# A change to a kernel

A Trainium2 kernel in Tile. Each change is traced through the code before it is run; then its result is given, and at the end why.

## The inputs

From the reference program:

~~~python
D_MODEL = 1024
BATCH = 1
SEQ = 256
DEPTH = 2
CHUNK = 64
N_META = 16
N_A_LAYERS = DEPTH // 2
N_B_LAYERS = DEPTH - N_A_LAYERS
D_RNN = 3 * D_MODEL // 2
N_LRU_BLOCKS = 16
LRU_BLOCK = D_RNN // N_LRU_BLOCKS
LRU_C = 8.0
CONV_A_WIDTH = 4
N_FOX_HEADS = 16
FOX_HEAD_DIM = D_MODEL // N_FOX_HEADS
Q_BLOCK = 128
D_FF = ((8 * D_MODEL // 3 + 255) // 256) * 256
CONV_F_WIDTH = 3
DN_ALPHA = (2 * DEPTH) ** 0.25
DN_BETA = (8 * DEPTH) ** -0.25
LN_EPS = 1e-5
D_FF_2 = 2752
HEAD_DIM = 64
HEAD_SLOTS = 16
NUM_BUCKETS = 32
T5_MAX_EXACT = 16
T5_MAX_DIST = 128
GATHER_Q_BLOCK = 32
RMS_EPS = 1e-6
NEG_INF = -1e30
MLA_HEADS = 8
MLA_NOPE = 64
MLA_ROPE = 32
MLA_V = 64
MLA_Q_LORA = 256
MLA_KV_LORA = 128
ROPE_THETA = 10000.0
NSA_HEADS = 8
NSA_GROUPS = 2
NSA_HPG = NSA_HEADS // NSA_GROUPS
NSA_CMP_LEN = 32
NSA_CMP_STRIDE = 16
NSA_CMP_HID = 256
NSA_SLC_BLOCK = 64
NSA_SLC_TOP = 8
NSA_WINDOW = 512
NSA_FORCED = 1e6
DIL_PAIRS = ((128, 1), (512, 4), (2048, 16))
DIL_HPG = 4
def setup_inputs(seed=0):
    out = dict(first_inputs(seed))
    for name, value in second_inputs(seed + 1).items():
        if name != "x":
            out[name + "_2"] = value
    return out
def setup_inputs(seed=0):
    import zlib
    import numpy as np
    out = dict(_drawn_inputs(seed))
    spreads = {}
    factors = {'a_conv_b': 2.803,
     'a_b_r': 8.0,
     'a_b_i': 8.0,
     'kv_f_b': 3.04,
     'f_conv_b': 6.01,
     'mla_q_norm_g_2': 8.0,
     'mla_kv_norm_g_2': 4.787,
     'mla_qk_g_2': 8.0,
     'nsa_cmp_pe_2': 3.775,
     'nsa_qk_g_2': 8.0,
     'dil_qk_g_2': 8.0,
     'moba_qk_g_2': 8.0}
    for name, (base, spread) in spreads.items():
        noise = np.random.default_rng([zlib.crc32(name.encode()), seed]).standard_normal(out[name].shape)
        drawn = base * np.exp(spread * noise) if base else spread * noise
        out[name] = jnp.asarray(drawn.astype(out[name].dtype))
    for name, factor in factors.items():
        out[name] = (out[name] * factor).astype(out[name].dtype)
    return out
~~~

## The kernel

This version passes the check below. Parts that the changes do not touch are left out, as marked.

~~~python
import math
import concourse.bass as bass
import concourse.tile as tile
from concourse import mybir
F32 = mybir.dt.float32
F32R = mybir.dt.float32r
AF = mybir.ActivationFunctionType
OP = mybir.AluOpType
AX = mybir.AxisListType
PSUM = bass.MemoryType.PSUM
DRAM = bass.MemoryType.DRAM
D = 1024
KC = 8
S = 256
NM = 16
L = S + NM
# ... lines 17 to 21 left out
class Kernel:
    def __init__(self, tc, a, out, dbg=None):
        self.tc, self.nc, self.a, self.out, self.dbg = tc, tc.nc, a, out, dbg
    def tile(self, shape, tag, dt=F32, bufs=None):
        self.n = getattr(self, "n", 0) + 1
        kw = {} if bufs is None else {"bufs": bufs}
        return self.sb.tile(list(shape), dt, tag=tag, name=f"{tag}_{self.n}", **kw)
    def psum(self, tag="s"):
        self.n = getattr(self, "n", 0) + 1
        return self.pp.tile([128, 512], F32, tag=tag, name=f"p{tag}_{self.n}")
# ... lines 32 to 40 left out
    def mm3(self, ps, wh, wl, xh, xl, start, stop):
        mm = self.nc.tensor.matmul
        mm(ps, wh, xh, start=start, stop=False)
        mm(ps, wh, xl, start=False, stop=False)
        mm(ps, wl, xh, start=False, stop=stop)
    def raw(self, src, k, w):
        parts = []
        step = min(k, 2048 // w)
        for k0 in range(0, k, step):
            kn = min(step, k - k0)
            t = self.tile([128, kn, w], "raw")
            rows = src[k0 * 128 : (k0 + kn) * 128]
            if len(src.shape) == 2:
                self.nc.sync.dma_start(t, rows.rearrange("(k p) c -> p k c", p=128))
            else:
                n = src.shape[2]
                for g in range(src.shape[1]):
                    self.nc.sync.dma_start(t[:, :, g * n : g * n + n], rows[:, g, :].rearrange("(k p) c -> p k c", p=128))
            parts.append((k0, kn, t))
        return parts
    def wsplit(self, parts, k, c0, w=128, eng="dve"):
        hi = self.tile([128, k, w], "wh", F32R)
# ... lines 63 to 66 left out
    def gemm_in(self, *args, **kw):
        for _ in self.gemm_steps(*args, **kw):
# ... lines 69 to 89 left out
        ps = self.psum("g")[:, : T + 2]
# ... lines 91 to 99 left out
    def gemm_out(self, W, K, xs, epilogue, load=None, mid=None, before=None, pool=False):
        nk = -(-K // 128)
        groups = [(k0, min(2, nk - k0)) for k0 in range(0, nk, 2)]
        for half in range(2):
            pss = [self.psum("g") for _ in range(4)]
            late = []
            rawt = {}
            for k0, kn in groups:
                if k0 % 4 == 0:
                    r0, r1 = k0 * 128, min(K, (k0 + 4) * 128)
                    nfull = (r1 - r0) // 128
                    t = self.tile([128, 4, 512], "raw")
                    cs = slice(half * 512, half * 512 + 512)
# ... lines 113 to 124 left out
                hi = self.tile([128, kn, 512], "wh", F32R)
# ... lines 126 to 140 left out
                def products(m, k0=k0, kn=kn, hi=hi, lo=lo, last=last):
                    for j in range(kn):
                        k = k0 + j
                        rr = min(128, K - k * 128)
                        xh, xl = xs(k)
                        ms = slice(m * 128, m * 128 + 128)
                        self.mm3(
                            pss[m][:, : xh.shape[-1]], hi[:rr, j, ms], lo[:rr, j, ms], xh, xl, k == 0, k == nk - 1
                        )
                    if last:
                        epilogue(half * 4 + m, pss[m][:, : xh.shape[-1]])
                for m in range(4):
                    if half == k0 == 0 and m == 3 and K == DF2:
                        late.append((products, m))
# ... lines 155 to 168 left out
        ps = self.psum("s")
# ... lines 170 to 175 left out
    def out_norm(self, W, K, xs, hp, T, gcol, bcol, x0, last=False, early=None, late=None, before=None):
        nc = self.nc
        x = self.x[:, :, x0 : x0 + T]
        mm = nc.tensor.matmul
# ... lines 180 to 183 left out
        if last:
            _, _, fh, fl, _ = self.pre
# ... lines 186 to 224 left out
        def mid():
# ... lines 226 to 232 left out
            mm(kp, self.onesD, s1, start=True, stop=True)
# ... lines 234 to 244 left out
        for c in range(5, 8):
            mm(mean, self.onesD, hp[:, c, :], start=c == 5, stop=False)
        mm(mean, self.onesD, st["S1"], start=False, stop=True)
        ms = self.psum("s")[:, :T]
        mm(ms, self.onesD, st["q", 6], start=True, stop=False)
        mm(ms, self.onesD, st["q", 7], start=False, stop=False)
        mm(ms, self.onesD, st["S2"], start=False, stop=True)
# ... lines 252 to 296 left out
    def load_x(self):
# ... lines 298 to 306 left out
        for c in range(KC):
            cs = slice(c * 128, c * 128 + 128)
# ... lines 309 to 316 left out
    def busy(self, n, src=None):
        ps = self.psum("s")
        src = self.onesD if src is None else src
        for _ in range(n):
            self.nc.tensor.matmul(ps[:, 0:128], self.onesD, src, start=True, stop=True)
    def recurrent(self):
# ... lines 323 to 365 left out
        def load_bands(h):
            pieces = [(0, 0, 0, 96, 0), (96, 0, 1, 32, 0), (0, 1, 1, 64, 32), (64, 1, 2, 64, 0), (0, 2, 2, 32, 64), (32, 2, 3, 96, 0)]
            for b, w in zip(bands, (a["a_w_r"], a["a_w_i"])):
# ... lines 369 to 372 left out
        def gates(sb):
# ... lines 374 to 380 left out
            for mc_ in range(3):
                kl = [(0, 1), (0, 1, 2), (1, 2)][mc_]
                nk = len(kl)
                wh = self.tile([128, 2, nk, 128], "wh", F32R)
# ... lines 385 to 390 left out
                for g in range(2):
# ... lines 392 to 396 left out
                    th.append(o)
                mm = m % 6
                if m >= 6:
                    lru(mm)
                sp = sp2[:, m : m + 1]
                nc.scalar.activation(tt[:, mm, :], th[0], AF.Tanh, bias=sp, scale=sp)
                msp = msp2[:, m : m + 1]
                nc.scalar.activation(asum[:, mm, :], th[0], AF.Exp, bias=msp, scale=msp)
                rc = rec[h][:, mm, :]
                nc.vector.scalar_tensor_tensor(rc, th[1], 1.0, rc, op0=OP.add, op1=OP.mult)
                w, t = asum[:, mm, :], tt[:, mm, :]
# ... lines 408 to 417 left out
        W = a["a_w_in"][0]
# ... lines 419 to 425 left out
        after = self.after = self.tile([128, 1], "after", bufs=1)
        held = []
        last = [None]
        GG = 1
        def gate_epi(m, ps):
            held.append((m, ps))
# ... lines 432 to 476 left out
    def conv_ffn(self, layer):
# ... lines 478 to 491 left out
        W = a["f_w_in"][layer]
# ... lines 493 to 508 left out
        for c0 in range(0, DF1, 256):
            w = min(256, DF1 - c0)
            pg = self.raw(W[:, c0 : c0 + w], KC, w)
            pv = self.raw(W[:, DF1 + c0 : DF1 + c0 + w], KC, w)
            for j in range(w // 128):
                ys = []
                for parts, m in ((pg, c0 // 128 + j), (pv, 22 + c0 // 128 + j)):
# ... lines 516 to 522 left out
                    ys.append(conv(m, ps))
# ... lines 524 to 540 left out
    def fox(self):
        nc, a = self.nc, self.a
        W = a["kv_w"]
        kT = self.big(0, [128, 8, L])
        qT = self.big(1, [128, 8, 258])
        V = self.big(2, [128, 2, D])
        VX = self.big(3, [128, 2, D])
        vbd, vM = VX[:64, 0, :], VX[:16, 1, :]
        def k_epi(m, ps):
            nc.scalar.copy(kT[:, m, :], ps)
        def v_epi(i, ps):
# ... lines 552 to 554 left out
            pt = self.psum("s")
            self.transpose(pt[:, 0:128], v[:, 16:144])
            self.transpose(pt[:, 128:256], v[:, 144:272])
            self.transpose(pt[:16, 256:384], v[:, 0:16])
            ms = slice(m * 128, m * 128 + 128)
            nc.vector.tensor_copy(V[:, :, ms], pt[:, 0:256].rearrange("p (a b) -> p a b", a=2))
            nc.vector.tensor_copy(vM[:, ms], pt[:16, 256:384])
        def q_epi(m, ps):
            nc.scalar.activation(qT[:, m, :], ps, AF.Copy, scale=-0.125)
        def vb(g):
            ps = self.psum("s")
            gsl = slice(g * 512, g * 512 + 512)
# ... lines 567 to 572 left out
        def sg_epi(i, ps):
# ... lines 574 to 577 left out
            gated.append((m, y))
# ... lines 579 to 584 left out
        for g in range(2):
            if g == 0:
# ... lines 587 to 615 left out
                cr = self.tile([128, 416], "m4", F32R, bufs=1)
                z = self.tile([128, 416], "p")
                nc.vector.memset(z, 0.0)
                nc.vector.tensor_copy(cr, z)
                eh = self.tile([128, 16], "eh", F32R, bufs=1)
                nc.vector.tensor_copy(eh, ehot)
                for o0, n in ((0, 144), (144, L)):
                    for b in (0, 64):
                        nc.vector.tensor_copy(cr[b : b + 16, o0 : o0 + n], cc[:, :n])
                        nc.vector.tensor_sub(cr[b + 32 : b + 48, o0 : o0 + n], cc[:, :n], cr[b : b + 16, o0 : o0 + n])
# ... lines 626 to 635 left out
            jobs = []
            for c in range(4 * g, 4 * g + 4):
                jobs += self.fox_pair(c, qT, kT, V, vbd, cr, eh, cmask, pmTs[c % 2], O)
            if g == 0:
# ... lines 640 to 643 left out
                self.pipeline(jobs, lambda i: 0 <= i < 8 and next(steps[i // 4], None))
        first = self.fox_first(qT, kT, vM, cc, selL, maskL, O)
# ... lines 646 to 652 left out
        self.pipeline(jobs, fill)
        for _ in sg:
# ... lines 655 to 660 left out
    def fox_first(self, qT, kT, vM, cc, selL, maskL, O):
        nc = self.nc
        qb = self.tile([128, 8, 32], "e")
        qf = qb.rearrange("p c j -> p (c j)")
        nc.vector.memset(qb, 0.0)
        nc.vector.tensor_copy(self.diag(qf[0:64], 0), qT[0:64, :, 0:2])
        nc.vector.tensor_copy(self.diag(qf[64:128], 2), qT[64:128, :, 0:2])
        ps = self.psum("s")
        for c in range(KC):
            nc.tensor.matmul(ps[:32, :16], qb[:, c, :], kT[:, c, 0:16], start=c == 0, stop=False)
        nc.tensor.matmul(ps[:32, :16], selL, cc[:, 0:16], start=False, stop=True)
        yield
        pl = self.tile([32, 16], "e")
        st = self.tile([32, 2], "st")
        self.softmax(pl, ps[:32, :16], maskL, st[:, 0:1], st[:, 1:2])
        nc.vector.tensor_scalar_mul(pl, pl, st[:, 1:2])
        yield
        ps = self.psum("s")
        self.transpose(ps[:16, :32], pl)
        plT = self.tile([16, 32], "e")
        nc.vector.tensor_copy(plT, ps[:16, :32])
        yield
        ps = self.psum("s")
        for c in range(KC):
            nc.tensor.matmul(ps[:, c * 32 : c * 32 + 32], vM[:, c * 128 : c * 128 + 128], plT, start=True, stop=True)
        nc.vector.tensor_copy(O[0:64, :, 0:2], self.diag(ps[0:64, 0:256], 0))
        nc.vector.tensor_copy(O[64:128, :, 0:2], self.diag(ps[64:128, 0:256], 2))
    def fox_pair(self, c, qT, kT, V, vbd, cr, eh, cmask, pmT, O):
# ... lines 689 to 702 stand in the diff
                self.softmax(P[:, sl], ps[:, sl], cmask[:, sl], st[:, 2 * i : 2 * i + 1], st[:, 2 * i + 1 : 2 * i + 2])
                nc.vector.tensor_scalar_mul(P[:, sl], P[:, sl], st[:, 2 * i + 1 : 2 * i + 2])
            nc.gpsimd.tensor_copy(ctx["PM"][:, :, hh, :], P[:, 0:288].rearrange("p (a b) -> p a b", a=2)[:, :, 0:16])
            ctx[hh] = P
        def F(hh):
            P = ctx[hh]
            ps = self.psum("s")
            self.transpose(ps[:, 0:128], P[:, 16:144])
            self.transpose(ps[:, 128:256], P[:, 160:288])
            self.transpose(ps[:, 256:384], P[:, 288:416])
            pt = self.tile([128, 384], "pt")
            nc.scalar.copy(pt, ps[:, :384])
            ctx["pt", hh] = pt
            if hh == 1:
                ps = self.psum("s")
                self.transpose(ps[:64, 0:128], ctx["PM"].rearrange("p a h k -> p (a h k)"))
                for i in range(2):
                    rr = slice(32 * i, 32 * i + 32)
                    nc.vector.tensor_copy(pmT[rr, 128 * i : 128 * i + 128], ps[rr, :128])
# ... lines 722 to 733 stand in the diff
    def diag(ap, off):
        return bass.AP(tensor=ap.tensor, offset=ap.offset + off, ap=[list(ap.ap[0]), [36, 8], [1, 2]])
    def softmax(self, P, ps, mask, mx, rden):
        nc = self.nc
        nc.vector.tensor_tensor_reduce(
            out=P, in0=ps, in1=mask, op0=OP.add, op1=OP.min, scale=1.0, scalar=3.0e38, accum_out=mx
        )
        nc.scalar.activation(P, P, AF.Exp, bias=mx, scale=-1.0, accum_out=rden)
        nc.vector.reciprocal(rden, rden)
    def ada(self, n):
        nc, a = self.nc, self.a
        if n:
            self.ada_late()
        for _ in range(min(n, 72 - self.ada_i)):
            l, b = divmod(self.ada_i // 2, 18)
            k0 = 4 * (self.ada_i % 2)
            self.ada_i += 1
            t = self.tile([128, 4, 512], "raw")
            nc.sync.dma_start(
                t, a["ada_w_2"][l, k0 * 128 : (k0 + 4) * 128, b * 512 : b * 512 + 512].rearrange("(k p) c -> p k c", p=128)
            )
            if k0 == 0:
                self.ada_sum = self.tile([128, 512], "p")
            s = self.ada_sum
            for k in range(4):
# ... lines 759 to 765 left out
            self.late.append((self.ada_i + 1, 18 * l + b, lambda l=l, b=b, s=s: self.ada_sums(l, b, s)))
    def ada_sums(self, l, b, s):
        nc = self.nc
        ps = self.psum("s")
# ... lines 770 to 783 left out
        self.late.append((self.ada_i + 1, 18 * l + b, columns))
# ... lines 785 to 790 left out
    def scales(self, l, n):
# ... lines 792 to 794 left out
        G = self.tile([128, 8], "G")
# ... lines 796 to 800 left out
    def ahead(self, l, f):
# ... lines 802 to 805 left out
        b = sh.unsqueeze(2).to_broadcast([128, KC, 2])
# ... lines 807 to 822 left out
    def ahead_x(self, m):
        G, sh, xh, xl, _ = self.pre
# ... lines 825 to 827 left out
    def modulate(self, G, sh, tags, mixer=False):
# ... lines 829 to 837 left out
        for c0 in range(0, KC, 2):
            t = self.tile([128, 2, S], "p")
            nc.vector.tensor_mul(t, self.X[:, c0 : c0 + 2, :], r.unsqueeze(1).to_broadcast([128, 2, S]))
# ... lines 841 to 851 left out
    def squares(self, m):
        q = self.tile([128, S], "e")
        self.nc.scalar.activation(q, self.X[:, m, :], AF.Square)
        if m == 0 or m > 5:
            self.sq.append(q)
# ... lines 857 to 870 left out
    def swiglu(self, l, f):
# ... lines 872 to 876 left out
        def gs(k):
            rows = 64 if k == 21 else 128
# ... lines 879 to 883 left out
            return hi[:rows, k % 8, :], lo[:rows, k % 8, :]
# ... lines 885 to 890 left out
        def before_norm(k, ps):
            us = [self.tile([128, S], "e") for _ in range(2)]
# ... lines 893 to 912 left out
        W = a["ffn_w_in_2"][l, f]
        for c0 in range(0, DF2, 256):
# ... lines 915 to 917 left out
            for j in range(-(-w // 128)):
                jw = min(128, w - j * 128)
                k = c0 // 128 + j
                if jw == 128:
                    engs = ["pool" if nlin > 1 and (k, i) in ((1, 1), (3, 0)) else "dve" for i in range(2)]
                    ops = [self.wsplit(p, KC, j * 128, eng=e) for p, e in zip((pa, pb), engs)]
                else:
                    hi = self.tile([128, KC, 128], "wh", F32R)
# ... lines 926 to 935 left out
                for hi, lo in ops:
# ... lines 937 to 939 left out
                    ps.append(p)
                if first:
                    closing.append(before_norm(k, ps))
# ... lines 943 to 957 left out
    def gemm_tm(self, *args):
        for _ in self.gemm_tm_steps(*args):
            pass
    def gemm_tm_steps(self, W, k_n, xh, xl, c0, w, epilogue):
        nc = self.nc
        ps = [self.psum("g")[:, :w] for _ in range(2)]
        step = 2
        parts = self.raw(W[:, c0 : c0 + w] if len(W.shape) == 2 else W, k_n, w)
        for k0, kn, t in parts:
            for j0 in range(0, kn, step):
                jn = min(step, kn - j0)
                hi = self.tile([128, jn, w], "wh", F32R)
                lo = self.tile([128, jn, w], "wl", F32R)
                self.split(hi, lo, t[:, j0 : j0 + jn, :])
                for tt in range(2):
                    ts_ = slice(tt * 128, tt * 128 + 128)
# ... lines 974 to 990 left out
    def rsqrt_narrow(self, st):
        nc = self.nc
        v, y, t, u = (self.tile([128, st.shape[-1]], "ns") for _ in range(4))
# ... lines 994 to 1011 left out
    def pipeline(self, jobs, fill=None):
        n = len(jobs)
        for i in range(-2, n + 3):
            for stage, at in ((0, i + 2), (1, i), (2, i - 2), (3, i - 3)):
                if 0 <= at < n and jobs[at][stage]:
                    jobs[at][stage]()
            if fill:
                fill(i)
    def attn_probs(self, ps, b0, b1, gates=None):
        nc = self.nc
        P = self.tile([128, 384], "p")
        st = self.tile([128, 4], "st")
        for i, (sl, b) in enumerate(((slice(0, 128), b0), (slice(128, 384), b1))):
            mx, rd = st[:, 2 * i : 2 * i + 1], st[:, 2 * i + 1 : 2 * i + 2]
            self.softmax(P[:, sl], ps[:, sl], b, mx, rd)
            if gates is None:
                nc.vector.tensor_scalar_mul(P[:, sl], P[:, sl], rd)
            else:
                nc.vector.tensor_scalar(P[:, sl], P[:, sl], rd, gates[i], op0=OP.mult, op1=OP.mult)
        return P
    def flip_probs(self, P):
        return self.flip3(P[:, 0:128], P[:, 128:256], P[:, 256:384])
    def flip3(self, *srcs):
        ps = self.psum("s")
        for i, s in enumerate(srcs):
            self.nc.tensor.transpose(ps[:, i * 128 : i * 128 + 128], s, self.J)
# ... lines 1038 to 1054 stand in the diff
        j = l // 2
        W = a["ev_w_in_2"][j]
        z = [self.big(0, [128, 1720]), self.big(1, [128, 1720])]
        def steps(c0, w):
            def epi(t, ps):
                nc.scalar.copy(z[t][:, c0 : c0 + w], ps)
            return self.gemm_tm_steps(W, KC, xh, xl, c0, w, epi)
        for _ in steps(0, 416):
            pass
        s6 = self.tile([128, 6], "st0")
        st = [s6[:, 0:3], s6[:, 3:6]]
        for t, s in enumerate(st):
            junk = self.tile([128, 256], "e")
            nc.scalar.activation(junk, z[t][:, 0:256], AF.Square, scale=1.0 / 16, accum_out=s[:, 0:1])
            nc.scalar.activation(junk[:, :128], z[t][:, 256:384], AF.Square, scale=128**-0.5, accum_out=s[:, 1:2])
            nc.scalar.activation(junk[:, :32], z[t][:, 384:416], AF.Square, scale=32**-0.5, accum_out=s[:, 2:3])
        self.rsqrt_table(s6)
        i = 0
        for cs in ((1440, 280), (928, 512)):
            for _ in steps(*cs):
                if i == 4:
                    ch, tab = self.mla_low(j, z, st)
                if i == 5:
                    q, kv = self.mla_up(j, ch)
                i += 1
        cmp = self.nsa_compress(j, z)
        kf, spare = self.mla_norm(z, st, q, kv, tab)
        next(cmp)
        rest = steps(416, 512)
        for _ in range(4):
# ... lines 1085 to 1093 left out
        sq, sk = (self.tile([128, 16], "st1") for _ in range(2))
# ... lines 1095 to 1100 left out
        mla = self.mla_jobs(q, kf, kv, o)
        def fill(i):
# ... lines 1103 to 1107 left out
            if i == 0:
                for _ in rest:
# ... lines 1110 to 1122 left out
    def put_o(self, oh, ol, ps):
        o = self.tile([128, S], "e")
        self.nc.vector.tensor_copy(o, ps)
        self.split(oh, ol, o, lo_eng="pool")
# ... lines 1127 to 1144 left out
        ps = [self.psum("s"), self.psum("s")]
# ... lines 1146 to 1160 left out
    def mla_up(self, j, ch):
        nc, a = self.nc, self.a
        q = self.big(3, [128, 2, 768])
        kv = self.big(4, [128, 2, 1024])
        def q_epi(c0, w):
            return lambda t, ps: nc.scalar.copy(q[:, t, c0 : c0 + w], ps)
        def kv_epi(c0, w):
            return lambda t, ps: nc.scalar.copy(kv[:, t, c0 : c0 + w], ps)
# ... lines 1169 to 1172 left out
        return q, kv
    def mla_norm(self, z, st, q, kv, tab):
# ... lines 1175 to 1177 left out
        for t in range(2):
            q3 = q[:, t, :].rearrange("p (h d) -> p h d", d=96)
            kv3 = kv[:, t, :].rearrange("p (h d) -> p h d", d=128)
# ... lines 1181 to 1186 left out
            bc = lambda o, n: s[:, o : o + 8].unsqueeze(2).to_broadcast([128, 8, n])
# ... lines 1188 to 1194 left out
            nc.gpsimd.tensor_copy(k3[:, :, 64:96], kr.to_broadcast([128, 8, 32]))
        return kf, B5[:, 1536:]
    def mla_jobs(self, q, kf, kv, o2):
        nc, a = self.nc, self.a
        mc = self.col_misc
        cm = self.tile([128, 256], "m1", bufs=1)
        nc.sync.dma_start(cm, a["const_causal"])
        jobs = []
        for c in range(4):
            ctx = {}
            def Ts(c=c, ctx=ctx):
                qk = self.tile([96, 2, 2, 256], ("wh", "wl")[c % 2])
                for n, src, perm, gain in (("q", q, self.J, mc[0:96, 9:10]), ("k", kf, self.ident, None)):
                    ps = self.psum("s")
                    for i in range(2):
                        for t in range(2):
                            o = i * 256 + t * 128
                            nc.tensor.transpose(
                                ps[:96, o : o + 128], src[:, t, (2 * c + i) * 96 : (2 * c + i) * 96 + 96], perm
                            )
                    x = qk[:, 0 if n == "q" else 1]
                    xf = x.rearrange("p i n -> p (i n)")
                    if gain is not None:
                        nc.scalar.activation(xf, ps[:96, :], AF.Copy, scale=gain)
                    else:
# ... lines 1220 to 1234 stand in the diff
        return jobs
    def rope(self, out, x, tab, h):
        nc = self.nc
        t1 = self.tile([128, h, 32], "e")
        t2 = self.tile([128, h, 32], "e")
        b = lambda i, sl: tab[:, i, sl].unsqueeze(1).to_broadcast([128, h, sl.stop - sl.start])
        lo, hi, al = slice(0, 16), slice(16, 32), slice(0, 32)
        nc.vector.tensor_mul(t1, x, b(0, al))
        nc.vector.tensor_mul(t2[:, :, lo], x[:, :, hi], b(1, lo))
        nc.vector.tensor_mul(t2[:, :, hi], x[:, :, lo], b(1, hi))
        nc.vector.tensor_add(out, t1, t2)
    def nsa_compress(self, j, z):
        nc, a = self.nc, self.a
        mc = self.col_misc
        con = self.tile([128, 264], "m2", bufs=1)
        nc.sync.dma_start(con, a["const_nsa"])
        bd, sum2, valid = con[:32, 0:128], con[:, 128:192], con[:, 192:193]
        w2 = self.tile([128, 2, 2, 64], "m3", bufs=1)
        nc.sync.dma_start(w2, a["nsa_cmp_w2_2"][j].rearrange("i (h p) d -> p i h d", p=128))
        Xcs = []
        for i, zc in enumerate((928, 1056)):
            ps = self.psum("s")
            for t in range(2):
                self.transpose(ps[:, t * 128 : t * 128 + 128], z[t][:, zc : zc + 128])
            Xc = self.tile([128, 16, 2, 16], "p")
            nc.gpsimd.memset(Xc, 0.0)
            for g in range(2):
                X = self.tile([128, 256], "e")
                r = slice(64 * g, 64 * g + 64)
# ... lines 1264 to 1266 left out
                nc.vector.tensor_add(
                    Xc[:, :, g, 0:15], v, mc[:, 11 + 16 * i : 27 + 16 * i].unsqueeze(2).to_broadcast([128, 16, 15])
                )
            Xcs.append(Xc)
        yield
        ws = []
        for i in range(2):
            for h in range(2):
                t = self.tile([128, 8, 256], "raw")
                rows = a["nsa_cmp_w1_2"][j, i, h * 1024 : h * 1024 + 1024, :]
                nc.sync.dma_start(t, rows.rearrange("(k p) c -> p k c", p=128))
                ws.append(t)
# ... lines 1279 to 1292 left out
        ps = self.psum("s")
        for h in range(2):
            nc.tensor.matmul(ps[:, h * 64 : h * 64 + 64], e[:, h * 128 : h * 128 + 128], sum2, start=True, stop=True)
        hs = self.tile([128, 2, 64], "e")
        hf = hs.rearrange("p h n -> p (h n)")
        nc.scalar.activation(hf, ps[:, 0:128], AF.Tanh, scale=0.5)
        nc.vector.scalar_tensor_tensor(hf, hf, 1.0, ps[:, 0:128], op0=OP.add, op1=OP.mult)
        ps = self.psum("s")
        for i in range(2):
            for h in range(2):
                nc.tensor.matmul(
                    ps[:32, i * 64 : i * 64 + 64], hs[:, h, i * 32 : i * 32 + 32], w2[:, i, h, :], start=h == 0, stop=h == 1
                )
        kv = self.tile([32, 2, 64], "e")
        nc.vector.tensor_scalar_mul(kv.rearrange("p i d -> p (i d)"), ps[:32, 0:128], 0.5)
# ... lines 1308 to 1310 left out
        nc.scalar.activation(junk, kv[:, 0, :], AF.Square, scale=0.125, accum_out=s[:32])
        self.rsqrt_narrow(s)
        yield
        nc.vector.tensor_scalar_mul(kv[:, 0, :], kv[:, 0, :], s[:32])
        bd3 = bd.rearrange("p (g d) -> p g d", g=2)
        kb = self.tile([32, 2, 64], "e")
        nc.vector.tensor_mul(kb, bd3, kv[:, 0:1, :].to_broadcast([32, 2, 64]))
        vb = self.tile([32, 2, 64], "m4", bufs=1)
        nc.vector.tensor_mul(vb, bd3, kv[:, 1:2, :].to_broadcast([32, 2, 64]))
        ps = self.psum("s")
# ... lines 1321 to 1324 left out
    def nsa_jobs(self, z, sq, sk, o2, cmp, spare):
# ... lines 1326 to 1330 left out
        F = B6[:, :1536].rearrange("p (i n) -> p i n", i=6)
# ... lines 1332 to 1334 left out
        def side():
            pk = self.psum("s")
            for t in range(2):
                y = self.tile([128, 512], "p")
                nc.vector.tensor_mul(
                    y.rearrange("p (c g d) -> p g c d", c=4, g=2),
                    z[t][:, 416:928].rearrange("p (g c d) -> p g c d", g=2, c=4),
                    sq[:, t * 8 : t * 8 + 8].rearrange("p (g c) -> p g c", g=2).unsqueeze(3).to_broadcast([128, 2, 4, 64]),
# ... lines 1343 to 1346 left out
                nc.scalar.activation(
                    F[:, 0:4, t * 128 : t * 128 + 128], ps.rearrange("p (c n) -> p c n", c=4), AF.Copy, scale=mc[:, 3:4]
                )
                for i, (zc, sc) in enumerate(((1184, 0), (1440, 2))):
                    zz = z[t][:, zc : zc + 128].rearrange("p (g d) -> p g d", g=2)
                    nc.vector.tensor_mul(zz, zz, sk[:, t * 4 + sc : t * 4 + sc + 2].unsqueeze(2).to_broadcast([128, 2, 64]))
                    self.transpose(pk[:, i * 256 + t * 128 : i * 256 + t * 128 + 128], z[t][:, zc : zc + 128])
            nc.vector.tensor_copy(F[:, 4:6, :], pk.rearrange("p (i n) -> p i n", i=2))
            yield
            for t in range(2):
# ... lines 1357 to 1363 left out
                gt.append(g)
# ... lines 1365 to 1368 left out
            for t in range(2):
                for c in range(4):
                    o = (t * 4 + c) * 32
                    nc.tensor.matmul(ps[:, o : o + 32], F[:, c, t * 128 : t * 128 + 128], kcb, start=True, stop=True)
# ... lines 1373 to 1384 left out
            nc.vector.tensor_reduce(out=s[:, 0, :], in_=lf, op=OP.min, axis=AX.X)
            nc.vector.tensor_sub(lf, lf, s[:, 0, :].unsqueeze(2).to_broadcast([128, 16, 16]))
            nc.scalar.activation(lf, lf, AF.Exp, scale=-1.0)
            nc.vector.tensor_reduce(out=s[:, 1, :], in_=lf, op=OP.add, axis=AX.X)
            nc.vector.reciprocal(s[:, 1, :], s[:, 1, :])
            for t in range(2):
                nc.vector.tensor_mul(
                    s[:, 2, t * 8 : t * 8 + 8].rearrange("p (c g) -> p g c", c=4),
                    s[:, 1, t * 8 : t * 8 + 8].rearrange("p (c g) -> p g c", c=4),
                    gt[t].rearrange("p (g c b) -> p g c b", g=2, c=4)[:, :, :, 0],
                )
            nc.vector.tensor_scalar_mul(s[:, 2, 0:8], s[:, 2, 0:8], valid)
            nc.vector.tensor_mul(lf, lf, s[:, 2, :].unsqueeze(2).to_broadcast([128, 16, 16]))
            yield
            for c2 in range(2):
                ps = self.psum("g")
                for cc in range(2):
                    for t in range(2):
                        src = lc[:, t, 2 * c2 + cc].rearrange("p g n -> p (g n)")
                        o = cc * 256 + t * 128
                        nc.tensor.transpose(ps[:32, o : o + 128], src, self.J)
                pc = (spare, B6[:, 1536:])[c2][:32]
                nc.vector.tensor_copy(pc, ps[:32, :])
                pct.extend([pc[:, 0:256], pc[:, 256:512]])
        jobs = []
# ... lines 1410 to 1438 stand in the diff
        xh, xl, _ = self.modulate(*self.scales(l, 1), ("xh", "xl"), True)
        j = l // 2
        mc = self.col_misc
        v = self.big(0, [128, 2, 1024])
        qT = self.big(3, [128, 8, 256])
        kT = self.big(4, [128, 8, 256])
        T1 = self.big(5, [128, 8, 256])
        T2 = self.big(6, [128, 8, 256])
        W = a["od_w_in_2"][j]
        ss = [None]
        def norm(x, n, t):
            if t == 0:
                ss[:] = [self.tile([128, 12], "st1")[:, 0 : 2 * n]]
            s = ss[0]
            xx = x.rearrange("p (h d) -> p h d", d=64)
            self.head_ms(s[:, t * n : t * n + n], xx, ("m1", "m4")[t])
            ss.append(xx)
            if t:
                self.rsqrt_narrow(s)
                for i, xx in enumerate(ss[1:]):
                    nc.vector.tensor_mul(xx, xx, s[:, i * n : i * n + n].unsqueeze(2).to_broadcast([128, n, 64]))
        def flips(dst, cs, z, z0, perm, gain):
            for i, c in enumerate(cs):
                ps = self.psum("s")
                for t in range(2):
# ... lines 1464 to 1470 left out
        def block(src, done, *hooks):
# ... lines 1472 to 1474 left out
            for i, _ in enumerate(self.gemm_tm_steps(src, KC, xh, xl, 0, 384, epi)):
                for f in hooks[i] if i < len(hooks) else ():
                    f()
            return z
        def qk(n):
            def done(t, ps):
                x = self.tile([128, 384], "p")
                nc.scalar.copy(x, ps)
                norm(x[:, 0 : 64 * n], n, t)
                return x
            return done
        def keep(o):
            def done(t, ps):
                nc.scalar.copy(v[:, t, o : o + 384], ps)
            return done
        def rest(t, ps):
            x = self.tile([128, 128], "e")
            nc.scalar.copy(x, ps[:, 0:128])
            nc.scalar.copy(v[:, t, 768:1024], ps[:, 128:384])
            norm(x, 2, t)
            return x
        def cols(base, pp):
            return W[:, base : base + 768].rearrange("k (g s c) -> k g s c", s=2, c=128)[:, :, pp, :]
        ot = self.big(1, [128, 3, 2, 256], F32R)
        o = {c: ot[:, i] for i, c in enumerate((2, 3, 0))}
        room = self.big(2, [128, 3, 768])
# ... lines 1501 to 1519 stand in the diff
            ps = dil[pp][2](i)
            if i:
                self.put_o(o[pp][:, 0, :], o[pp][:, 1, :], ps)
        def do(f, *args):
            return lambda: f(*args)
        DS, DF = ([d[k] for d in dil] for k in range(2))
        gq, gm = mc[:, 5:6], mc[:, 7:8]
        def fq(pp, z):
            return do(flips, qT, [pp, 2 + pp, 4 + pp], z, 0, self.J, gq)
        def fk(pp, z):
            return do(flips, kT, [pp, 2 + pp, 4 + pp], z, 0, self.ident, None)
        z = block(W[:, 2304:2688], qk(6))
        z = block(
            W[:, 2688:3072], rest, (), (), (), [do(flips, qT, [6, 7], z, 0, self.J, gm), do(flips, kT, [6], z, 2, self.ident, None)]
        )
        nc.sync.dma_start(T2[:, 4:8, :], self.toeplitz(4, 4))
        z = block(cols(0, 0), qk(6), (), (), (), [do(flips, kT, [7], z, 0, self.ident, None)])
        nc.sync.dma_start(T1, self.toeplitz(8, 8))
        nc.sync.dma_start(T2[:, 0:4, :], self.toeplitz(16, 4))
        z = block(cols(768, 0), qk(6), [do(S, 0)], [do(S, 1)], [do(S, 2)], [fq(0, z)], [do(S, 3)])
        z = block(
            cols(0, 1), qk(6), [do(F, 0)], [do(F, 1), do(V, 0)], [do(F, 2), do(V, 1)], [fk(0, z)], [do(F, 3), do(V, 2)]
        )
        z = block(cols(768, 1), qk(6), [do(V, 3), do(DS[0], 0)], (), [do(DS[0], 1)], [fq(1, z)])
        block(cols(1536, 0), keep(0), (), (), (), (), [fk(1, z)])
# ... lines 1545 to 1560 left out
    def dilated(self, pp, qT, kT, v, T1, T2, room):
        nc = self.nc
        Ps, pts, ps_o = {}, {}, []
        def S(i):
            r = slice(64 * i, 64 * i + 64)
            s0 = self.psum("s")
            s1 = [self.psum("g"), self.psum("g")]
            P0 = self.tile([128, 3, 128], "p")
            P1 = room[i].rearrange("p (g n) -> p g n", g=3)
            st = self.tile([128, 2, 3], "st4")
            for g in range(3):
                c = 2 * g + pp
                h = g * 4 + 2 * pp + i
                Th = T1[:, h, :] if h < 8 else T2[:, h - 8, :]
                a0 = s0[:, g * 128 : g * 128 + 128]
                a1 = s1[g // 2][:, (g % 2) * 256 : (g % 2) * 256 + 256]
                nc.tensor.matmul(a0, qT[r, c, 0:128], kT[r, c, 0:128], start=True, stop=True)
                nc.tensor.matmul(a1, qT[r, c, 128:256], kT[r, c, :], start=True, stop=True)
                for t, (ps, P, b) in enumerate(((a0, P0[:, g, :], Th[:, 128:256]), (a1, P1[:, g, :], Th))):
                    nc.vector.tensor_tensor_reduce(
                        out=P, in0=ps, in1=b, op0=OP.add, op1=OP.min, scale=1.0, scalar=3.0e38, accum_out=st[:, t, g : g + 1]
                    )
            m = self.tile([128, 2, 2], "st5")
            nc.vector.tensor_reduce(out=m[:, 0, :], in_=st, op=OP.min, axis=AX.X)
            for t, P in enumerate((P0, P1)):
                nc.scalar.activation(P, P, AF.Exp, bias=m[:, 0, t : t + 1], scale=-1.0, accum_out=m[:, 1, t : t + 1])
            nc.vector.reciprocal(m[:, 1, :], m[:, 1, :])
            for t, P in enumerate((P0, P1)):
                nc.vector.tensor_scalar_mul(P, P, m[:, 1, t : t + 1])
            Ps[i] = P0, P1
        def F(i):
            P0, P1 = Ps[i]
# ... lines 1593 to 1609 stand in the diff
        nc, a = self.nc, self.a
        tab = self.tile([33, 16], "t5t", bufs=1)
        nc.gpsimd.memset(tab, 1.0)
        nc.sync.dma_start(tab[0:32, :], a["t5_bias_2"])
        self.scr = self.dp.tile([20, 384], F32, name="t5scr")
        both = self.big(6, [128, 4, 384])
        oh, e = both[:33], both[64:80]
        nc.sync.dma_start(oh, a["const_t5"].rearrange("p (i c) -> p i c", i=4))
        yield
        for i in range(4):
            ps = self.psum("s")
            nc.tensor.matmul(ps[:16, :384], tab, oh[:, i, :], start=True, stop=True)
            nc.scalar.copy(e[:, i, :], ps[:16, :384])
        yield
        for i, (h0, h1, s0) in enumerate(((8, 16, 0), (0, 4, 8), (4, 8, 12), (8, 12, 16))):
            nc.sync.dma_start(self.scr[s0 : s0 + h1 - h0, :], e[h0:h1, i, :])
    def toeplitz(self, h0, n):
        s = self.scr
        return bass.AP(tensor=s.tensor, offset=s.offset + h0 * 384, ap=[[1, 128], [384, n], [1, 256]])
    def store(self):
        nc = self.nc
        for t in range(2):
            for h in range(2):
                ps = self.psum("s")
                for c in range(4):
                    self.transpose(ps[:, c * 128 : c * 128 + 128], self.X[:, 4 * h + c, t * 128 : t * 128 + 128])
# ... lines 1636 to 1654 left out
    def load_columns(self):
        a = self.a
        r = lambda ap: ap.rearrange("(c p) -> c p", p=128)
        rr = lambda n: a[n].rearrange("l (c p) -> (l c) p", p=128)
# ... lines 1659 to 1666 left out
    def load_columns2(self):
        a = self.a
        r = lambda ap: ap.rearrange("(c p) -> c p", p=128)
        rr = lambda n: a[n].rearrange("l (c p) -> (l c) p", p=128)
        sa, sb = (self.tile([128, 4, 128], "p") for _ in range(2))
        self.staged = []
        def put(dst, name, pieces):
            self.staged.append((name, dst, self.stage(dst, pieces)))
        put(sa[:, 0], "ln", [rr(n) for n in ("ln1_g", "ln1_b", "ln2_g", "ln2_b")] + [a["norm_g_2"].rearrange("l n (c p) -> (l n c) p", p=128)])
# ... lines 1676 to 1692 left out
        self.staged.append(("misc", misc, 51))
# ... lines 1694 to 1707 left out
    def dump(self, name, x, sl=slice(None)):
        if self.dbg and name in self.dbg and name != "out":
            self.nc.sync.dma_start(self.dbg[name].rearrange("(c p) t -> p c t", p=128), x)
    def run(self, upto=99):
        tc, a = self.tc, self.a
        with (
            tc.tile_pool(name="sb", bufs=1) as self.sb,
            tc.tile_pool(name="ps", bufs=1, space=PSUM) as self.pp,
            tc.tile_pool(name="dram", bufs=1, space=DRAM) as self.dp,
        ):
            orig = self.tile
            bufs = {"raw": 5, "wh": 5, "wl": 5, "e": 9, "p": 5, "pt": 3, "st": 8, "G": 4, "ns": 7, "st0": 1, "st1": 4, "st4": 3, "st5": 3}
# ... lines 1720 to 1732 left out
            def psum(tag="s"):
                self.n += 1
                return self.pp.tile([128, 512], F32, tag="p" + tag, name=f"p{tag}_{self.n}", bufs=pb[tag])
# ... lines 1736 to 1843 left out
~~~

## The check

Each version is built for the chip and then run in the instruction-level simulator with its race detector on. The run must end, and the outputs must be finite and agree with the reference within bounds. A version can fail by a data race, a semaphore race, a deadlock, NaN or inf, wrong values, a read of memory that it has not written, or a refusal by the build. The simulator fills memory that was never written with NaN and refuses most reads of bytes that still belong to an earlier tile. Tile gives a tile its slot at its first write; tiles of one tag take their slots in the order in which the code first writes them, while other ready work may be reordered; a deadlock over slots is found when the kernel is built.

## Change 1, to the kernel above

~~~diff
--- before.py
+++ after.py
@@ -689,14 +689,17 @@
         nc = self.nc
         ctx = {}
         def S(hh):
-            h = c * 2 + hh
-            r = slice(64 * hh, 64 * hh + 64)
             if hh == 0:
                 ctx["PM"] = self.tile([128, 2, 2, 16], "pm", bufs=2)
-            ps = self.psum("s")
-            nc.tensor.matmul(ps[:, :416], eh[r, h : h + 1].to_broadcast([64, 128]), cr[r, :], start=True, stop=False)
-            nc.tensor.matmul(ps[:, 0:144], qT[r, c, 2:130], kT[r, c, 0:144], start=False, stop=False)
-            nc.tensor.matmul(ps[:, 144:416], qT[r, c, 130:258], kT[r, c, 0:272], start=False, stop=True)
+                both = [(slice(64 * i, 64 * i + 64), c * 2 + i, self.psum("s")) for i in range(2)]
+                ctx["ps"] = [b[2] for b in both]
+                for r, h, ps in both:
+                    nc.tensor.matmul(ps[:, :416], eh[r, h : h + 1].to_broadcast([64, 128]), cr[r, :], start=True, stop=False)
+                for r, h, ps in both:
+                    nc.tensor.matmul(ps[:, 0:144], qT[r, c, 2:130], kT[r, c, 0:144], start=False, stop=False)
+                for r, h, ps in both:
+                    nc.tensor.matmul(ps[:, 144:416], qT[r, c, 130:258], kT[r, c, 0:272], start=False, stop=True)
+            ps = ctx["ps"][hh]
             P = self.tile([128, 416], "p")
             st = self.tile([128, 4], "st")
             for i, sl in enumerate((slice(0, 144), slice(144, 416))):
@@ -722,12 +725,15 @@
         def Vs():
             ps = self.psum("s")
             nc.tensor.matmul(ps[:, 0:256], vbd[:, c * 128 : c * 128 + 128], pmT, start=True, stop=False)
-            for j in range(2):
-                pt = ctx["pt", j]
-                rr = slice(64 * j, 64 * j + 64)
-                hs = slice(c * 128 + 64 * j, c * 128 + 64 * j + 64)
-                nc.tensor.matmul(ps[rr, 128:256], V[:, 1, hs], pt[:, 256:384], start=False, stop=False)
-                nc.tensor.matmul(ps[rr, 0:256], V[:, 0, hs], pt[:, 0:256], start=False, stop=True)
+            for t in (1, 0):
+                for j in range(2):
+                    pt = ctx["pt", j]
+                    rr = slice(64 * j, 64 * j + 64)
+                    hs = slice(c * 128 + 64 * j, c * 128 + 64 * j + 64)
+                    if t:
+                        nc.tensor.matmul(ps[rr, 128:256], V[:, 1, hs], pt[:, 256:384], start=False, stop=False)
+                    else:
+                        nc.tensor.matmul(ps[rr, 0:256], V[:, 0, hs], pt[:, 0:256], start=False, stop=True)
             nc.scalar.copy(O[:, c, 2:258], ps[:, :256])
         return [(None, lambda hh=hh: S(hh), lambda hh=hh: F(hh), Vs if hh else None) for hh in range(2)]
     @staticmethod
@@ -1038,17 +1044,22 @@
         pt = self.tile([128, 384], "pt")
         self.nc.scalar.copy(pt, ps[:, :384])
         return pt
-    def pv(self, ps, V0, V1, pt):
+    def pv(self, heads):
         mm = self.nc.tensor.matmul
-        mm(ps[:, 0:128], V0, pt[:, 0:128], start=True, stop=True)
-        mm(ps[:, 128:256], V0, pt[:, 128:256], start=True, stop=False)
-        mm(ps[:, 128:256], V1, pt[:, 256:384], start=False, stop=True)
-    def scores(self, qT, kT, tag="g"):
-        ps = self.psum(tag)
+        for ps, V0, V1, pt in heads:
+            mm(ps[:, 0:128], V0, pt[:, 0:128], start=True, stop=True)
+        for ps, V0, V1, pt in heads:
+            mm(ps[:, 128:256], V0, pt[:, 128:256], start=True, stop=False)
+        for ps, V0, V1, pt in heads:
+            mm(ps[:, 128:256], V1, pt[:, 256:384], start=False, stop=True)
+    def scores(self, heads, tag="g"):
+        pss = [self.psum(tag) for _ in heads]
         mm = self.nc.tensor.matmul
-        mm(ps[:, 0:128], qT[:, 0:128], kT[:, 0:128], start=True, stop=True)
-        mm(ps[:, 128:384], qT[:, 128:256], kT, start=True, stop=True)
-        return ps
+        for ps, (qT, kT) in zip(pss, heads):
+            mm(ps[:, 0:128], qT[:, 0:128], kT[:, 0:128], start=True, stop=True)
+        for ps, (qT, kT) in zip(pss, heads):
+            mm(ps[:, 128:384], qT[:, 128:256], kT, start=True, stop=True)
+        return pss
     def even_mixer(self, l):
         nc, a = self.nc, self.a
         xh, xl, _ = self.modulate(*self.scales(l, 1), ("xh", "xl"), True)
@@ -1220,15 +1231,17 @@
                         nc.vector.tensor_copy(xf, ps[:96, :])
                     ctx[n] = x
             def Ss(i, c=c, ctx=ctx):
-                ps = self.scores(ctx["q"][:, i, :], ctx["k"][:, i, :])
+                (ps,) = self.scores([(ctx["q"][:, i, :], ctx["k"][:, i, :])])
                 ctx[i] = self.attn_probs(ps, cm[:, 128:256], cm)
             def Fs(i, c=c, ctx=ctx):
                 ctx["pt", i] = self.flip_probs(ctx[i])
             def Vs(c=c, ctx=ctx):
                 po = self.psum("s")
+                heads = []
                 for i in range(2):
                     v = slice((2 * c + i) * 128 + 64, (2 * c + i) * 128 + 128)
-                    self.pv(po[64 * i : 64 * i + 64, 0:256], kv[:, 0, v], kv[:, 1, v], ctx["pt", i])
+                    heads.append((po[64 * i : 64 * i + 64, 0:256], kv[:, 0, v], kv[:, 1, v], ctx["pt", i]))
+                self.pv(heads)
                 self.put_o(o2[0][:, c, :], o2[1][:, c, :], po[:, 0:256])
             for i in range(2):
                 jobs.append((None if i else Ts, lambda i=i, f=Ss: f(i), lambda i=i, f=Fs: f(i), Vs if i else None))
@@ -1410,29 +1423,35 @@
         mm = nc.tensor.matmul
         for c in range(4):
             ctx = {}
-            for g in range(2):
-                for b in range(2):
+            for b in range(2):
+                for g in range(2):
                     def Ss(c=c, g=g, b=b, ctx=ctx):
                         h = g * 4 + c
-                        r = slice(64 * g, 64 * g + 64)
-                        ps = self.scores(F[r, c, :], F[r, 4 + b, :])
+                        if g == 0:
+                            rows = [slice(64 * i, 64 * i + 64) for i in range(2)]
+                            ctx["ps", b] = self.scores([(F[r, c, :], F[r, 4 + b, :]) for r in rows])
+                        ps = ctx["ps", b][g]
                         gg = [gt[t][:, h * 3 + 1 + b : h * 3 + 2 + b] for t in range(2)]
                         ctx[g, b] = self.attn_probs(ps, T[:, h, 128:256], T[:, h, :], gg)
                     def Fs(g=g, b=b, ctx=ctx):
                         ctx["pt", g, b] = self.flip_probs(ctx[g, b])
-                    def Vs(c=c, g=g, b=b, ctx=ctx):
-                        if g == 0 and b == 0:
+                    def Vs(c=c, b=b, ctx=ctx):
+                        if b == 0:
                             ctx["po"] = self.psum("g")
                         po = ctx["po"]
-                        o = po[64 * g : 64 * g + 64, 0:256]
-                        pt = ctx["pt", g, b]
-                        vs = slice((1312, 1568)[b] + 64 * g, (1312, 1568)[b] + 64 * g + 64)
-                        mm(o, z[0][:, vs], pt[:, 0:256], start=b == 0, stop=False)
-                        mm(o[:, 128:256], z[1][:, vs], pt[:, 256:384], start=False, stop=False)
-                        if g == 1 and b == 1:
+                        for t in range(2):
+                            for g in range(2):
+                                o = po[64 * g : 64 * g + 64, 0:256]
+                                pt = ctx["pt", g, b]
+                                vs = slice((1312, 1568)[b] + 64 * g, (1312, 1568)[b] + 64 * g + 64)
+                                if t:
+                                    mm(o[:, 128:256], z[1][:, vs], pt[:, 256:384], start=False, stop=False)
+                                else:
+                                    mm(o, z[0][:, vs], pt[:, 0:256], start=b == 0, stop=False)
+                        if b == 1:
                             mm(po[:, 0:256], vb[0].rearrange("p g d -> p (g d)"), pct[c], start=False, stop=True)
                             self.put_o(o2[0][:, 4 + c, :], o2[1][:, 4 + c, :], po[:, 0:256])
-                    jobs.append((None, Ss, Fs, Vs))
+                    jobs.append((None, Ss, Fs, Vs if g else None))
         return side(), jobs
     def odd_mixer(self, l):
         nc, a = self.nc, self.a
@@ -1501,19 +1520,24 @@
         po, pr = {}, {}
         def S(h):
             pp, i = divmod(h, 2)
-            r = slice(64 * i, 64 * i + 64)
+            if i == 0:
+                rows = [slice(64 * x, 64 * x + 64) for x in range(2)]
+                pr[h], pr[h + 1] = self.scores([(qT[r, 6 + pp, :], kT[r, 6 + pp, :]) for r in rows], "s")
             Th = T2[:, 4 + h, :]
-            pr[h] = self.attn_probs(self.scores(qT[r, 6 + pp, :], kT[r, 6 + pp, :], "s"), Th[:, 128:256], Th)
+            pr[h] = self.attn_probs(pr[h], Th[:, 128:256], Th)
         def F(h):
             pr[h] = self.flip_probs(pr[h])
         def V(h):
             pp, i = divmod(h, 2)
             if i == 0:
-                po[pp] = self.psum("s")
-            vs = slice(768 + h * 64, 832 + h * 64)
-            self.pv(po[pp][64 * i : 64 * i + 64, 0:256], v[:, 0, vs], v[:, 1, vs], pr[h])
-            if i:
-                self.put_o(o[2 + pp][:, 0, :], o[2 + pp][:, 1, :], po[pp][:, 0:256])
+                return
+            po[pp] = self.psum("s")
+            heads = []
+            for x in range(2):
+                vs = slice(768 + (h - 1 + x) * 64, 832 + (h - 1 + x) * 64)
+                heads.append((po[pp][64 * x : 64 * x + 64, 0:256], v[:, 0, vs], v[:, 1, vs], pr[h - 1 + x]))
+            self.pv(heads)
+            self.put_o(o[2 + pp][:, 0, :], o[2 + pp][:, 1, :], po[pp][:, 0:256])
         P1 = [[room[:, 0], room[:, 1]], [room[:, 2], room[:, 0]]]
         dil = [self.dilated(pp, qT, kT, v, T1, T2, P1[pp]) for pp in range(2)]
         def DV(pp, i):
@@ -1593,17 +1617,19 @@
             pts[i] = [self.flip3(P0[:, g, :], P1[:, g, 0:128], P1[:, g, 128:256]) for g in range(3)]
         def V(i):
             if i == 0:
-                ps_o.append(self.psum("s"))
+                return None
+            ps_o.append(self.psum("s"))
             mm = nc.tensor.matmul
-            o = ps_o[0][64 * i : 64 * i + 64, 0:256]
             for g in range(3):
-                vs = slice(384 * pp + g * 128 + i * 64, 384 * pp + g * 128 + i * 64 + 64)
-                pt = pts[i][g]
-                if g == 0:
-                    mm(o, v[:, 0, vs], pt[:, 0:256], start=True, stop=False)
-                mm(o[:, 128:256], v[:, 1, vs], pt[:, 256:384], start=False, stop=False)
-                if g > 0:
-                    mm(o, v[:, 0, vs], pt[:, 0:256], start=False, stop=g == 2)
+                for t in ((0, 1), (1, 0), (1, 0))[g]:
+                    for x in range(2):
+                        o = ps_o[0][64 * x : 64 * x + 64, 0:256]
+                        vs = slice(384 * pp + g * 128 + x * 64, 384 * pp + g * 128 + x * 64 + 64)
+                        pt = pts[x][g]
+                        if t:
+                            mm(o[:, 128:256], v[:, 1, vs], pt[:, 256:384], start=False, stop=False)
+                        else:
+                            mm(o, v[:, 0, vs], pt[:, 0:256], start=g == 0, stop=g == 2)
             return ps_o[0][:, 0:256]
         return S, F, V
     def t5(self):
~~~

### Trace

1. Hunks in order.
   - fox_pair S: both heads' score tiles (PSUM tag "s") are taken at hh 0, and matmuls alternate row halves.
   - fox_pair Vs: the value matmuls are reordered, t=1 for both halves, then t=0.
   - pv/scores: both now take a list of heads and interleave them.
   - mla_jobs: Ss unpacks a list of one; Vs collects two heads.
   - nsa_jobs: loops become b outer, g inner; two "g" banks are taken at g 0; Vs runs only at g 1, reading both heads' "pt" tiles.
   - odd_mixer S/V: "s" banks are taken in pairs; V works only at odd h.
   - dilated V: V(0) returns None; V(1) does both halves, reading pts[0] and pts[1] (tag "pt").

2. fox S. At hh 0, `ctx["ps"]` holds two banks. Head 0 reads rows 0-63 and head 1 rows 64-127 of `eh`, `cr`, `qT`, `kT`. Are two row tiles writing one bank at once? No: each has its own `self.psum("s")`, and two live tiles never share a bank. Each bank opens with start=True over 0:416, then accumulates 0:144 and 144:416, as before. Job hh=1 takes `ctx["ps"][1]`, filled in the preceding job. `r` and `h` are no longer used after the loop in the printed part. This hunk's values hold.

3. fox slots. The second bank is held from S(0) until S(1)'s softmax, one pipeline trip later. F, Vs and the fill take more "s" banks meanwhile. The count `pb["s"]` is left out; gemm_out keeps four "g" tiles, so at most four banks remain for "s". The held bank needs only DVE work to be freed, and that work needs no later "s" bank: a "p" and an "st" slot suffice. Each P is freed after F and the gpsimd copy. With "p": 5 that closes.

4. fox Vs. The opening matmul covers all 128 partitions and columns 0:256 with start=True, setting every bit. The four following ones all have start=False. For j=0 the writes go to partitions 0-63, for j=1 to 64-127: column tiles with K=128, one row tile. The order of addition is all that moves. Does stop=True before the other half ends matter? `last_mm` acts as flags 0 on the chip, by the Trainium skill's PSUM page. Closed there.

5. pv. Head 0 does start on 0:128 for its quadrants, then head 1 likewise for its own. The second pass has start=True on 128:256, clearing bits over the bank in those quadrants, but 0:128 receives no later add. Third pass adds on 128:256, with bits set by pass two. Groups in different quadrants are independent. The result is correct.

6. mla. `(ps,) = self.scores([...])` unpacks one tile. Vs at i=1 reads `ctx["pt", 0]` and `ctx["pt", 1]`, both already required by the old code. No new lifetime.

7. nsa order. Jobs per c are now (g0,b0), (g1,b0), (g0,b1), (g1,b1). S at g 0 stores `ctx["ps", b]`; g 1 reads index 1. Fs binds its own g and b. Vs binds b and is kept for g=1 only; its inner `for g` is local. po: b=0 starts in each half's quadrants, then t=1 adds on 128:256; b=1 adds; the last matmul covers 128 partitions with bits set. Sums match the old ones.

8. nsa slots. pipeline runs `(2, i - 2), (3, i - 3)`: at i=4 it does F(2), then V(1). Live "pt" tiles are those of jobs 0, 1 and 2: three, against `"pt": 3`. At i=5, F(3) comes after V(1) has freed two. At i=6, F(4), then V(3): jobs 2, 3, 4. It fits exactly. "g": two scores plus one po, and scores are freed by DVE alone; within four.

9. odd S/F/V. S(0) fills pr[0], pr[1] with banks; S(1) replaces pr[1] by probabilities. S(2), S(3) likewise. The hooks run F0; F1, V0; F2, V1; F3, V2; then V3. V1 reads the tiles of F0 and F1 with F2's also live: three "pt" tiles. F3 follows V1. It fits, and pr[h-1] is not overwritten in between.

10. dilated V. F(i) is `pts[i] = [self.flip3(...) for g in range(3)]`, and flip3 writes `pt = self.tile([128, 384], "pt")` with no bufs argument. So F(0) fills three "pt" slots, the entire count. Formerly V(0) read `pts[0]` alone and freed all three before `pts[1]` was needed. Now V(0) is `return None`, and every reader of `pts[0]` stands in V(1), beside readers of `pts[1]`. Six tiles are named as inputs of one interleaved sequence, for three slots.

11. Can the interleaving still drain? V(1), g=0, runs: t=0 x=0 reads pts[0][0]; t=0 x=1 reads pts[1][0]; t=1 x=0 reads pts[0][0] again; t=1 x=1. pts[1][0] is the fourth tile, so its `scalar.copy` needs a slot of pts[0]. None is free before the second instruction: pts[0][0] has a reader third, pts[0][1] and pts[0][2] have readers at g=1 and g=2. In code order the second matmul waits for a copy that waits for the third matmul.

12. Could reordering break the cycle? The x=0 matmuls write partitions 0-63 and the x=1 ones 64-127, so no bytes overlap. If the scheduler regards them as free of each other, all x=0 work could move ahead and free pts[0]. But both write one PSUM tile in one bank, where dependencies are held at bank level and TensorE pairs keep queue order. That ordering makes the cycle real. The exact edge is not printed.

13. Could the count be larger? The printed table says `"pt": 3`, and the diff leaves it alone; lines after it are left out, as are lines 1545-1560 that call DF and DV. Whatever their order, V(1) needs F(0) and F(1), and the new V(0) releases nothing. Values in dilated are otherwise right: g=0 starts each half over 0:256, later ones add, and what V returns is used only under `if i:`.

14. Weighing. The PSUM regroupings, nsa and MoBA hooks hold. The fault is six "pt" tiles demanded with three slots in dilated V(1). It would be met when the kernel is built, as a slot cycle. What remains for a pass is a left-out raise of the count or a reordering of the two halves. The forecast is a deadlock.

Verdict before the run: it deadlocks (chance of passing: 17 in 100).

### Result

The version deadlocked.

~~~text
DeadlockException: Deadlock detected!
Tile pt_2878_18993 (needed by I-18994, InstTensorCopy from kernel.py::1045) is waiting for a slot of tag 'pt' of pool 'sb' (bufs=3); all of that tag's slots are held by pt_2868_18949, pt_2870_18955, pt_2872_18961.
Tile ps_2896_19077 (needed by I-19078, InstMatmult from kernel.py::1043) is waiting for a slot of tag 'ps' of pool 'ps' (bufs=4); all of that tag's slots are held by ps_2877_18989, ps_2879_18995, ps_2881_19001, ps_2891_19047.
Tile pg_2931_19241 (needed by I-19252, InstMatmult from kernel.py::43) is waiting for a slot of tag 'pg' of pool 'ps' (bufs=4); all of that tag's slots are held by pg_2918_19155, pg_2919_19156, pg_2920_19157, pg_2921_19158.
Tile wh_2965_19439 (needed by I-19441, InstTensorCopy from kernel.py::37) is waiting for a slot of tag 'wh' of pool 'sb' (bufs=5); all of that tag's slots are held by wh_2925_19190, wh_2936_19248, wh_2938_19276, wh_2956_19376, wh_2958_19380.
Tile raw_2993_19648 (needed by I-19649, InstDMACopy from kernel.py::54) is waiting for a slot of tag 'raw' of pool 'sb' (bufs=5); all of that tag's slots are held by raw_2954_19372, raw_2955_19374, raw_2976_19516, raw_2977_19518, raw_2992_19646.
If the tiles on a line above must be live at the same time, raise bufs= for their tag or give some of them another tag.
  line 1866, in kernel: with tile.TileContext(nc) as tc:
~~~

## Trying a fix

Steps 10 and 11 found this fault. The first line is their cycle: pt_2878 is the fourth flip of a pair, and pt_2868, pt_2870 and pt_2872 are head 0's three, held until V(1). Head 1's flips need storage outside tag "pt"; its own P0 and P1 fit exactly.

~~~diff
--- before.py
+++ after.py
@@ -1615,5 +1615,17 @@
         def F(i):
             P0, P1 = Ps[i]
-            pts[i] = [self.flip3(P0[:, g, :], P1[:, g, 0:128], P1[:, g, 128:256]) for g in range(3)]
+            pts[i] = []
+            for g in range(3):
+                srcs = (P0[:, g, :], P1[:, g, 0:128], P1[:, g, 128:256])
+                if i == 0:
+                    pt = self.flip3(*srcs)
+                    pts[i].append((pt[:, 0:256], pt[:, 256:384]))
+                else:
+                    ps = self.psum("s")
+                    for k, s in enumerate(srcs):
+                        nc.tensor.transpose(ps[:, k * 128 : k * 128 + 128], s, self.J)
+                    nc.scalar.copy(P1[:, g, :], ps[:, 0:256])
+                    nc.scalar.copy(P0[:, g, :], ps[:, 256:384])
+                    pts[i].append((P1[:, g, :], P0[:, g, :]))
         def V(i):
             if i == 0:
@@ -1628,7 +1640,7 @@
                         pt = pts[x][g]
                         if t:
-                            mm(o[:, 128:256], v[:, 1, vs], pt[:, 256:384], start=False, stop=False)
+                            mm(o[:, 128:256], v[:, 1, vs], pt[1], start=False, stop=False)
                         else:
-                            mm(o, v[:, 0, vs], pt[:, 0:256], start=g == 0, stop=g == 2)
+                            mm(o, v[:, 0, vs], pt[0], start=g == 0, stop=g == 2)
             return ps_o[0][:, 0:256]
         return S, F, V
~~~

Each pair then takes three "pt" slots, and the interleaved products stay. No space is added. Head 1's "p" tile and room slice live until V(1); room[:, 1] is not reused by the second pair, and the second pair's head 1 is the last user of room[:, 0]. The risk is the left-out hook order: five "p" slots or four "s" banks might close another cycle, or a second fault might appear. A pass is likely. Chance of passing: 80 in 100.

The patched version passed the check.

The run confirms that the slot cycle is gone and that the build needs no further "pt" slot; the patched version was not run on a chip. The patch cures the fault for the check and keeps the interleaved products. Head 1's "p" tile and room slice are held until V(1). "need storage outside tag "pt"" is too strong: flips taken per g could also serve. No other printed place needs mending.

## Why change 1 failed

A slot in Tile is released only after its tile's last reader, so a tile that must be written before an earlier tile's last reader can run needs a slot of its own. The message gives bufs=3 for "pt". Before the change `V(0)` held every reader of `pts[0]` and waited for no tile of `F(1)`; the waits on "ps", "pg", "wh" and "raw" likely queue up behind the cycle.

On a chip. The build stops while the instructions are being ordered, so no program exists and nothing reaches a chip.

The trace in hindsight. The forecast of a deadlock was right, and steps 10 and 11 decided it. Recounting step 8 gives jobs 0, 1, 2 at i=4 and jobs 2, 3, 4 at i=6, three tiles each. Step 9's hook order likewise gives three. Step 4 said of `Vs` in `fox_pair` that the order of addition is all that moves; it does not move. Each half still adds its `V[:, 1, hs]` product before its `V[:, 0, hs]` product, and only the order in which the two halves' matmuls are issued changes.

Step 12 rested on an edge that is not printed, and step 13 on left-out lines for the count and the calls. The message settles the count with bufs=3, and shows that no reordering of the x=0 matmuls rescued the build. The patched version keeps the other regroupings and the one in `dilated`, and passes.

To carry over. When matmuls of two heads are interleaved and the first head's consumer moves into the second's, count the tiles that both producers make per call, with any other live tiles of the tag, against its `bufs`, up to the first instruction that can release a slot: one "pt" per head fitted in the other functions, three per head did not.
